# A change to a kernel

A Trainium2 kernel in raw Bass. Each change is traced through the code before it is run; then its result is given, and at the end why.

## The inputs

From the reference program:

~~~python
D_MODEL = 1024
BATCH = 1
SEQ = 512
DEPTH = 1
DEC_BATCH = 8
DEC_SEQ = 4
PAST_LEN = 4096
PAGE_SIZE = 128
SC_DIM = D_MODEL
SC_CONV_W = 3
SSD_EXPAND = 2
SSD_INNER = SSD_EXPAND * D_MODEL
SSD_HEADDIM = 64
SSD_HEADS = SSD_INNER // SSD_HEADDIM
SSD_GROUPS = 4
SSD_STATE = 128
SSD_CONV_W = 4
SSD_CONV_DIM = SSD_INNER + 2 * SSD_GROUPS * SSD_STATE
SSD_CHUNK = 128
MEM_LEN = 256
MEM_HEADS = 4
MEM_HEAD_DIM = D_MODEL // MEM_HEADS
MEM_DIM = MEM_HEADS * MEM_HEAD_DIM
N_BRANCHES = 3
IN_SIZES = (SC_DIM, SC_DIM, SC_DIM, SSD_INNER, SSD_CONV_DIM, SSD_HEADS, MEM_DIM, N_BRANCHES * D_MODEL)
IN_PROJ_DIM = 3 * SC_DIM + SSD_INNER + SSD_CONV_DIM + SSD_HEADS + MEM_DIM + N_BRANCHES * D_MODEL
N_EXP_GROUPS = 4
EXP_PER_GROUP = 8
N_EXPERTS = N_EXP_GROUPS * EXP_PER_GROUP
EXP_TOPK = 2
EXP_FF = 512
MOE_BLOCK = 128
ALPHA = (2 * DEPTH) ** 0.25
BETA = (8 * DEPTH) ** -0.25
LN_EPS = 1e-5
RMS_EPS = 1e-6
kernel_name = "hybrid_sconv_ssd_memxattn_hiermoe_deepnorm_step"
~~~

The reference program's inputs, by name, type and shape:

~~~text
x_prompt: float32 [1, 512, 1024]
x_sample: float32 [8, 4, 1024]
mem_prompt: float32 [1, 256, 1024]
cache_mem_k: float32 [1, 8, 256, 4, 256]
cache_mem_v: float32 [1, 8, 256, 4, 256]
state_sconv: float32 [1, 8, 2, 1024]
state_ssd_conv: float32 [1, 8, 3, 3072]
state_ssd: float32 [1, 8, 32, 64, 128]
w_in: float32 [1, 1024, 12320]
w_sconv: float32 [1, 3, 1024]
w_sconv_out: float32 [1, 1024, 1024]
w_ssd_conv: float32 [1, 4, 3072]
b_ssd_conv: float32 [1, 3072]
ssd_dt_bias: float32 [1, 32]
ssd_a_log: float32 [1, 32]
ssd_d: float32 [1, 32]
ssd_norm_w: float32 [1, 2048]
w_ssd_out: float32 [1, 2048, 1024]
w_mem_k: float32 [1, 1024, 1024]
w_mem_v: float32 [1, 1024, 1024]
w_mem_out: float32 [1, 1024, 1024]
w_o: float32 [1, 1024, 1024]
ln1_g: float32 [1, 1024]
ln1_b: float32 [1, 1024]
w_router_grp: float32 [1, 1024, 4]
b_router_grp: float32 [1, 4]
w_router_exp: float32 [1, 1024, 32]
b_router_exp: float32 [1, 32]
w_exp_in: float32 [1, 32, 1024, 1024]
w_exp_out: float32 [1, 32, 512, 1024]
ln2_g: float32 [1, 1024]
ln2_b: float32 [1, 1024]
~~~

## The kernel

This version passes the check below. Parts that the changes do not touch are left out, as marked.

~~~python
from contextlib import ExitStack, contextmanager
import concourse.bass as bass
from concourse import mybir
F32 = mybir.dt.float32
F32R = mybir.dt.float32r
I32 = mybir.dt.int32
U32 = mybir.dt.uint32
ALU = mybir.AluOpType
ACT = mybir.ActivationFunctionType
AX = mybir.AxisListType
ds = bass.ds
P = 128
D = 1024
KT = D // P
SEQ, NSEQ, LS = 512, 8, 4
SAMP = NSEQ * LS
T = SEQ + SAMP
HT = T // 2
TT = -(-T // P)
TPAD = TT * P
INNER, HEADS, HD, GROUPS, NS = 2048, 32, 64, 4, 128
HG = HEADS // GROUPS
GT = HG * HD // P
XT = INNER // P
CT = XT + 2 * GROUPS
CHUNKS = SEQ // P
MEM, MH, MHD = 256, 4, 256
NG, EPG, NE, FF = 4, 8, 32, 512
ALPHA = 2.0 ** 0.25
LN_EPS, RMS_EPS = 1e-5, 1e-6
SLAB = 1024
RING = 4
TMP = 576
UP3, UP4 = SEQ + 2 + NSEQ * (LS + 2), SEQ + 3 + NSEQ * (LS + 3)
N_X, N_S, N_Z, N_B, N_A, N_KV, N_M, N_O = 24, 32, 16, 24, 16, 16, 16, 8
DENSE = N_X + N_S + N_Z + N_B + N_A + N_KV + N_M + N_O
STEPS = GROUPS * CHUNKS
# ... lines 38 to 41 left out
ESLAB = 12
ERAW, ESPL = 12, 4
NB = NE + 1
OV0 = DENSE + NB * ESLAB
# ... lines 46 to 53 stand in the diff
    def done(self, ins):
        ins.then_inc(self.sem, 1)
        self.n += 1
        return ins
    def sync(self):
        self.eng.wait_ge(self.sem, self.n + self.shift)
    @contextmanager
    def loop(self, times, steps):
        start = self.n
        with self.eng.Fori(0, times) as i:
            self.shift = i * steps
            yield i
        assert self.n - start == steps, (self.n - start, steps)
        self.shift, self.n = 0, start + times * steps
def build(nc, A):
    with ExitStack() as ctx:
        at = [nc.sbuf_base + 31 & ~31]
        def place(name, shape, dt=F32, base=None):
            size = 4
            for s in shape[1:]:
                size *= s
            size = size + 31 & ~31
            where = at[0] if base is None else base
            if base is None:
                at[0] += size
            assert where + size <= nc.sbuf_usable_end, (name, where + size - nc.sbuf_usable_end)
            return nc.alloc_sbuf_tensor_at(name, shape, dt, offset=where)
# ... lines 81 to 84 left out
        def sem(name):
            return ctx.enter_context(nc.semaphore(name))
        ps = ctx.enter_context(nc.psum_tensor("ps", [P, 8, 512], F32))
        cst = place("cst", [P, CW])
# ... lines 89 to 91 left out
        acs_tok = place("acs_tok", [P, TT, HEADS])
        dte_tok = place("dte_tok", [P, TT, HEADS])
        dec = place("dec", [P, CHUNKS, HEADS])
        decs = place("decs", [P, NSEQ, HEADS])
        small = place("small", [P, 48])
# ... lines 97 to 99 left out
        normw = place("normw", [P, XT])
# ... lines 101 to 104 left out
        xh = place("xh", [P, KT, T], F32R, r_x)
        xl = place("xl", [P, KT, T], F32R, r_x + KT * T * 4)
        tmp_at = at[0]
        tmp = place("tmp", [P, RING, TMP])
# ... lines 109 to 111 left out
        r_m = region(KT * T * 4)
        merged = place("merged", [P, KT, T], F32, r_m)
        hT = place("hT", [P, 2, HG * HD], F32, r_m)
        bc = place("bc", [P, 2, HG, P], F32, r_m + 8192)
        r_v = at[0]
# ... lines 117 to 125 stand in the diff
        cvnew = place("cvnew", [P, CT, NSEQ + 1, 3], F32, t0 + 2304)
        xraw = place("xraw", [P, KT, TPAD], F32, r_m)
        wdt = place("wdt", [P, KT, HEADS], F32, t0 + 4896)
# ... lines 129 to 132 left out
        s0 = t0
        Ef = place("Ef", [P, 2, GT, P], F32, s0)
        xdt = place("xdt", [P, HG * HD], F32, s0 + 4096)
        xdtd = place("xdtd", [P, HG * HD], F32, s0 + 6144)
        btok = place("btok", [P, NS], F32, s0 + 8192)
# ... lines 138 to 163 stand in the diff
        mv = place("mv", [P, 2, D], F32, r_t)
        mmh = place("mmh", [P, KT, MEM], F32R, r_t + 8192)
        mml = place("mml", [P, KT, MEM], F32R, r_t + 16384)
# ... lines 167 to 223 left out
        x_in = [sem(f"x_in{i}") for i in range(4)]
        raw_in = [sem(f"raw_in{i}") for i in range(RING)]
        w_hi = sem("w_hi")
        w_lo = sem("w_lo")
        w_free = sem("w_free")
        evac = sem("evac")
        tmp_free = sem("tmp_free")
        dve_c, pool_c = sem("dve_c"), sem("pool_c")
        x_hi, x_lo = sem("x_hi"), sem("x_lo")
        dt_mm, dt_v, dt_a, acs_st = sem("dt_mm"), sem("dt_v"), sem("dt_a"), sem("acs_st")
        pads, silu_done = sem("pads"), sem("silu_done")
        bc_in, ef_in = [sem(f"bc_in{i}") for i in range(2)], [sem(f"ef_in{i}") for i in range(2)]
        pe_a, pe_b, seg, mexp, mready, xdtd_ready, grp_done = (
# ... lines 237 to 248 stand in the diff
                 "g_in0 g_in1 sc_out0 sc_out1 cur cur_ov fin_in0 fin_in1 gate_v gd_a f_mm f_v f_a f_sd f_p f_st ov_p on").split()
        Z = {n_: sem("z_" + n_) for n_ in names}
        eraw_in = [sem(f"eraw_in{i}") for i in range(ERAW)]
        S0, U0, n, u = {}, {}, 0, 0
        for name, slabs, units in (("X", N_X, 24), ("S", N_S, 32), ("Z", N_Z, 16), ("B", N_B, 16), ("A", N_A, 16),
                                   ("KV", N_KV, 0), ("M", N_M, 16), ("O", N_O, 0)):
            S0[name], U0[name] = n, u
            n, u = n + slabs, u + units
# ... lines 257 to 262 stand in the diff
            return 16 * (b // RING + 1) if i is None else i * (16 * k // RING) + 16 * (b // RING + 1)
        def prompt_sample(flat, pad):
            w = LS + pad
# ... lines 266 to 270 left out
        def _(sp_):
            def load(b, i=None, k=0):
                sp_.wait_ge(w_lo, ix(b + 1, i, k))
                src = A["slabs"][b] if i is None else A["slabs"][ds(ix(b, i, k), 1)].rearrange("o p n -> p (o n)")
                sp_.dma_start(raw[:, b % RING], src).then_inc(raw_in[b % RING], 16)
# ... lines 276 to 290 left out
            sp_.dma_start(cst[:], A["cst"]).then_inc(in_sem["cst"], 16)
            sp_.dma_start(wsc[:], A["wsc"]).then_inc(in_sem["conv"], 16)
            sp_.dma_start(sprev[:], A["sprev"]).then_inc(in_sem["conv"], 16)
            sp_.dma_start(normw[:], A["normw"]).then_inc(in_sem["norm"], 16)
# ... lines 295 to 312 left out
            def load_ef(it):
                g, c = divmod(it, CHUNKS)
                e = g * (CHUNKS - 1) + c - 1
                cols = A["acs"][HG * g:HG * g + HG, c * P:c * P + P].rearrange("(t two) l -> two t l", two=2)
                for half in range(2):
                    sp_.dma_start(Ef[HD * half:HD * half + HD, e % 2], cols[half].partition_broadcast(HD)).then_inc(ef_in[e % 2], 16)
            def spill(j):
# ... lines 320 to 328 left out
            for it in range(STEPS):
                b = S0["S"] + 2 * it
                if it + 2 < STEPS:
                    sp_.wait_ge(mexp, it + 1)
# ... lines 333 to 339 left out
                if it + 2 < STEPS and (it + 2) % CHUNKS:
                    sp_.wait_ge(grp_done, it + 1)
                    load_ef(it + 2)
                load(b + RING + 1)
# ... lines 344 to 372 stand in the diff
            sp_.dma_start(al[:].bitcast(F32), A["ald"].rearrange("k p t -> p k t")).then_inc(Z["a_in"], 16)
            sp_.dma_start(memraw[:], A["memT"]).then_inc(Z["mem_in"], 16)
            stream(S0["A"] + RING, N_A + N_KV, 4)
            sp_.wait_ge(Z["kv_a"], 1)
            sp_.dma_start(A["mk"].rearrange("(m p) d -> p m d", p=P), mk[:]).then_inc(stored, 16)
            sp_.wait_ge(Z["kv_a"], 2)
# ... lines 379 to 384 left out
            sp_.wait_ge(w_free, RING + S0["O"])
# ... lines 386 to 435 left out
            def rows(ap, t):
# ... lines 437 to 451 left out
        def _(pe):
            pe.sem_inc(w_free, RING)
            def slab_unit(b, ub, sh, sl, i=None, k=0, ku=0, first=True, last=True, koff=0):
                pe.wait_ge(w_lo, ix(b + RING + 1, i, k))
                if first:
                    pe.wait_ge(evac, ix(ub + 1, i, ku))
                s = b % RING
                for kk in range(KT):
                    col = slice(kk * P, kk * P + P)
                    for m, (w, x) in enumerate(((wh, sh), (wh, sl), (wl, sh))):
                        for half in range(2):
                            r = nc.tensor.matmul(ps[:, 2 * (ub % 2) + half, 0:HT], w[:, s, col],
                                                 x[:, koff + kk, half * HT:half * HT + HT],
                                                 start=first and kk == 0 and m == 0,
                                                 stop=last and kk == KT - 1 and m == 2)
                r.then_inc(w_free, 1)
# ... lines 468 to 488 left out
            pe.wait_ge(in_sem["cst"], 16)
# ... lines 490 to 513 left out
            for it in range(STEPS):
                g, c = divmod(it, CHUNKS)
                b, u, at_ = S0["S"] + 2 * it, U0["S"] + 2 * it, slice(c * P, c * P + P)
# ... lines 517 to 529 left out
                pe.wait_ge(mready, it + 1)
                pe.wait_ge(btok_ready, it + 1)
                for h in range(HG):
                    nc.tensor.matmul(ps[HD * (h % 2):HD * (h % 2) + HD, 6, (h // 2) * P:(h // 2) * P + P],
                                     xdt[:, h * HD:h * HD + HD], Mt[:, it % 2, h], start=True, stop=True)
# ... lines 535 to 588 stand in the diff
                        pe.wait_ge(Z["a_in"], 32)
                    src = (ah, al) if m >= 2 else (xh, xl)
                    slab_unit(S0["A"] + m, U0["A"] + m, *src, i, 4, 4)
            pe.wait_ge(evac, 2 + U0["M"])
            pe.wait_ge(Z["mem_lo"], 1)
            for what in range(2):
                if what:
                    pe.wait_ge(Z["kv_a"], 1)
# ... lines 597 to 817 left out
        def _(act):
            act.sem_inc(evac, 2)
            def split(b, i=None, k=0):
                act.wait_ge(raw_in[b % RING], fills(b, i, k))
                act.wait_ge(w_free, ix(b + 1, i, k))
                nc.scalar.activation(wh[:, b % RING], raw[:, b % RING], ACT.Copy).then_inc(w_hi, 1)
            def pair(ub):
                return ps[:, 2 * (ub % 2):2 * (ub % 2) + 2, 0:HT]
            def take(b, ub, i=None, k=0, ku=0):
                act.wait_ge(w_free, ix(b + RING + 1, i, k))
                act.wait_ge(tmp_free, ix(ub + 1, i, ku))
            def evacuate(b, ub, func, i=None, k=0, ku=0):
                take(b, ub, i, k, ku)
                nc.scalar.activation(tmp[:, ub % RING, 0:T].rearrange("p (h t) -> p h t", h=2), pair(ub), func).then_inc(evac, 1)
# ... lines 832 to 839 left out
            def conv_in(m, dst, first, i=None):
# ... lines 841 to 848 left out
                row = cv[:, m % 2]
# ... lines 850 to 875 left out
            def decays(it):
# ... lines 877 to 884 left out
                for h in range(HG):
                    r = nc.scalar.activation(Mt[:, it % 2, h], bc[:, it % 2, h], ACT.Relu, scale=-1.0,
                                             bias=acs_tok[:, c, g * HG + h:g * HG + h + 1])
# ... lines 888 to 912 left out
            for it in range(STEPS):
                b, k, r = S0["S"] + 2 * it, it // 4, 2 * (it % 4)
                act.wait_ge(pe_a, it + 1)
                nc.scalar.activation(btok[:], ps[:, 6, 0:P], ACT.Copy).then_inc(btok_ready, 1)
# ... lines 917 to 925 left out
                evacuate_s(r + 1, k)
                if it % 4 == 1:
# ... lines 928 to 965 stand in the diff
                split(b + 2)
                if m == 7:
                    act.wait_ge(Z["mem_in"], 16)
                    nc.scalar.activation(mmh[:], memraw[:], ACT.Copy).then_inc(Z["mem_hi"], 1)
            for what in range(2):
                for kk in range(KT):
                    split(S0["KV"] + KT * what + kk + 2)
                act.wait_ge(w_free, RING + S0["KV"] + KT * (what + 1))
                if what:
                    act.wait_ge(Z["mem_lo"], 1)
                for m in range(2):
                    r = nc.scalar.activation((mk, mv)[what][:, m].rearrange("p (h n) -> p h n", h=2), ps[:, 2 * m:2 * m + 2, :], ACT.Copy)
                r.then_inc(Z["kv_a"], 1)
# ... lines 979 to 982 left out
            def softmax(it):
# ... lines 984 to 986 left out
                nc.scalar.activation(prob[:, it % 2], ps[:, 4 + it % 2, 0:MEM], ACT.Exp, bias=stat[:, 1, it:it + 1],
                                     scale=MHD ** -0.5, accum_out=stat[:, 2, it:it + 1]).then_inc(Z["sm_exp"], 1)
# ... lines 989 to 1096 left out
            last = DENSE + KT + ESLAB * (NE - 1)
# ... lines 1098 to 1126 left out
        def _(pool):
            pool.wait_ge(in_sem["conv"], 64)
            with pool.Fori(0, CT // 4) as i:
                for m in range(4):
# ... lines 1131 to 1134 left out
                    pool.wait_ge(tmp_free, ix(m + 1, i, 4))
                    nc.gpsimd.tensor_copy(seqs[:, :, 0:3], cvprev[:, tile].rearrange("p o b l -> p (o b) l"))
                    nc.gpsimd.memset(slot[:, 0:3], 0.0).then_inc(pads, 1)
                    pool.wait_ge(evac, ix(m + 3, i, 4))
# ... lines 1139 to 1173 stand in the diff
            p_.sync()
            pool.dma_start(A["vtab"].rearrange("(b s) o -> b (s o)", s=P), vinit[:]).then_inc(Z["tab_st"], 16)
            pool.wait_ge(w_free, RING + DENSE)
# ... lines 1177 to 1197 left out
                pool.sem_inc(Z["on"], 1)
# ... lines 1199 to 1207 left out
                pool.sem_inc(Z["on"], 1)
# ... lines 1209 to 1232 left out
                    pool.sem_inc(Z["on"], 1)
# ... lines 1234 to 1240 left out
                    pool.sem_inc(Z["on"], 1)
# ... lines 1242 to 1250 left out
        def _(dve):
# ... lines 1252 to 1256 left out
            def low(b, i=None, k=0):
                dve.wait_ge(w_hi, ix(b + 1, i, k))
                s = b % RING
                v.tensor_tensor(wl[:, s], raw[:, s], wh[:, s].bitcast(F32), ALU.subtract).then_inc(w_lo, 1)
# ... lines 1261 to 1273 left out
                dve.wait_ge(in_sem["cst"], 16)
# ... lines 1275 to 1338 left out
            def conv_a(j):
# ... lines 1340 to 1345 left out
                row, w_ = vrow[:, 0:n_], lambda k: wsc[:, j, k:k + 1]
# ... lines 1347 to 1359 left out
            def product_a(j):
                ub = triple(j)[2]
                t_, w = tmp[:, ub % RING], LS + 2
# ... lines 1363 to 1373 left out
            for it in range(STEPS):
                g, c = divmod(it, CHUNKS)
                s, b, k, at_ = it % 2, S0["S"] + 2 * it, it // 4, slice(c * P, c * P + P)
                of8 = lambda t_: t_[:, c, g * HG:g * HG + HG].unsqueeze(2).to_broadcast([P, HG, HD])
# ... lines 1378 to 1392 left out
                tiles, h3 = xs[:, g * GT:g * GT + GT, at_], as8(hT[:, g % 2])
                intra = ps[:, 6, :].rearrange("p (j t) -> p j t", j=GT)
                if c:
# ... lines 1396 to 1404 left out
                    v.tensor_tensor(h3, h3, as8(ps[:, 4, :]), ALU.add).then_inc(grp_done, 1)
                else:
# ... lines 1407 to 1411 left out
                    v.tensor_copy(h3, as8(ps[:, 4, :])).then_inc(grp_done, 1)
                low(b + 3)
                if it % 4 == 1:
                    product_a(2 * k)
                if it % 4 == 2:
                    conv_a(2 * k + 1)
# ... lines 1418 to 1496 stand in the diff
                if m % 4 >= 2:
                    dve.wait_ge(evac, u + 3)
                    g_, y_ = tmp[:, m % 4 - 2, 0:T], tmp[:, m % 4, 0:T]
# ... lines 1500 to 1503 left out
                if m % 4 == 3:
                    c_.sync()
                    dve.sem_inc(tmp_free, 4)
                if m == 8:
                    dve.wait_ge(Z["mem_hi"], 1)
                    v.tensor_tensor(mml[:], memraw[:], mmh[:].bitcast(F32), ALU.subtract).then_inc(Z["mem_lo"], 1)
# ... lines 1510 to 1512 left out
            v.tensor_copy(mkT[:].rearrange("p (a f) m -> p a (f m)", a=4), ps[:, 4:8, :]).then_inc(Z["mkT_v"], 1)
# ... lines 1514 to 1564 left out
            for t in range(TT):
                n = min(P, T - t * P)
                row = x1[0:n, t, 0:512]
# ... lines 1568 to 1687 left out
            def h_low(n_, i=None, k=0):
                dve.wait_ge(Z["hT_hi"], ix(n_ + 1, i, k))
                v.tensor_tensor(hTl[:].rearrange("p k q -> p (k q)"), ps[:, 4, :], hTh[:].rearrange("p k q -> p (k q)").bitcast(F32),
                                ALU.subtract).then_inc(Z["hT_lo"], 1)
            def y_out(n_, s, bend, i=None, k=0, kb=0, fill=None):
                dve.wait_ge(w_free, ix(RING + bend + 1, i, kb))
                if fill is not None or n_ >= 2:
                    dve.wait_ge(Z[f"sc_out{s}"], fill if fill is not None else ix(16 * (n_ // 2), i, 16))
                v.tensor_copy(yb[:, s, 512:1024], ps[:, 6, :]).then_inc(Z["y_ev1"], 1)
            for b in range(3):
# ... lines 1698 to 1704 stand in the diff
                elow(DENSE + b)
            hidden(0)
# ... lines 1707 to 1724 left out
            last = DENSE + KT + ESLAB * (NE - 1)
# ... lines 1726 to 1769 left out
def kernel(**inputs):
# ... lines 1771 to 1773 left out
    I = {k: np.asarray(v)[0] if np.asarray(v).ndim and k not in ("x_prompt", "x_sample", "mem_prompt") else np.asarray(v)
# ... lines 1775 to 1778 left out
    def cols(w):
        return w.reshape(w.shape[0] // P, P, *w.shape[1:]).transpose(1, 0, *range(2, w.ndim + 1))
    w = I["w_in"]
    o_b, o_c, o_x, o_z = 0, D, 2 * D, 3 * D
# ... lines 1783 to 1785 left out
    o_g = o_q + D
    def pick(a, m):
        return tiles(w[:, a:a + m])
    def mix(*lists):
        return [t for group in zip(*lists) for t in group]
    b_in = [tiles(I["w_ssd_out"][h * D:(h + 1) * D]) for h in range(2)]
# ... lines 1792 to 1794 left out
    scanned, gated = [], []
    for k in range(0, KT, 2):
# ... lines 1797 to 1803 stand in the diff
    x = np.concatenate([I["x_prompt"].reshape(SEQ, D), I["x_sample"].reshape(SAMP, D), np.zeros((TPAD - T, D), np.float32)])
    conv = lambda a: np.concatenate([a[..., INNER:], a[..., :INNER]], -1)
    tri = np.triu(np.ones((P, P), np.float32))
    same = np.kron(np.eye(NSEQ, dtype=np.float32), np.ones((LS, LS), np.float32))
    cst = np.zeros((P, CW), np.float32)
    cst[:, C_ID:C_ID + P] = np.eye(P)
    cst[:, C_TRI:C_TRI + P] = tri
# ... lines 1811 to 1816 stand in the diff
    cst[:, C_IOTA:C_IOTA + NE] = NE - np.arange(NE)
    cst[:, C_E128:C_E128 + NE] = P * np.arange(NE)
# ... lines 1819 to 1840 left out
    A, arrays = {}, {}
    for name, a in ins.items():
        arrays["in_" + name] = np.ascontiguousarray(a)
        A[name] = nc.dram_tensor("in_" + name, a.shape, mybir.dt.from_np(a.dtype), kind="ExternalInput").ap()
    for name, shape in SHAPES.items():
        A[name] = nc.dram_tensor("out_" + name, shape, F32, kind="ExternalOutput").ap()
    A["acs"] = nc.dram_tensor("acs_dram", (HEADS, T), F32).ap()
# ... lines 1848 to 1865 left out
~~~

## The check

Each version is built for the chip and then run in the instruction-level simulator with its race detector on. The run must end, and the outputs must be finite and agree with the reference within bounds. A version can fail by a data race, a semaphore race, a deadlock, NaN or inf, wrong values, a read of memory that it has not written, or a refusal by the build. The simulator fills memory that was never written with NaN and refuses most reads of bytes that still belong to an earlier tile. The race detector takes semaphore waits and drains, with what follows from them, as order. Queue order serves between TensorE's matmuls and transposes, except in the row-tile case below; on another engine it does not order a compute instruction's write after an earlier compute instruction's read, whatever the distance. It also counts as data races, when nothing orders them, two engines on one PSUM bank and 32-partition quadrant, reads included; two matmuls from different row tiles of one tiling mode into one bank and quadrant; and two Pool instructions in which different Q7 cores both read or both write the same 16 partitions, the cores being counted from each operand's start partition. A wait on an engine's compute instruction covers its earlier compute instructions. Most reads of SBUF or PSUM bytes last written under another tensor's name are refused, padding included.

## Change 1, to the kernel above

~~~diff
--- before.py
+++ after.py
@@ -46,8 +46,8 @@
 SKIP = 1 << 20
 C_ID, C_TRI, C_STRI, C_SUF, C_ONE = 0, 128, 256, 384, 512
 C_STRIS, C_SUFS, C_BM, C_IOTA, C_E128, C_TOK, C_G = 640, 672, 704, 712, 744, 776, 786
-C_OB, C_VAL = 790, 798
-CW = 800
+C_OB, C_VAL, C_MEAN = 790, 798, 800
+CW = 928
 class Count:
     def __init__(self, eng, sem):
         self.eng, self.sem, self.n, self.shift = eng, sem, 0, 0
@@ -117,9 +117,9 @@
         at[0] += KT * T * 4
         r_hi = region(XT * T * 4)
         xs = place("xs", [P, XT, T], F32, r_hi)
-        yh = place("yh", [P, XT, T], F32R, r_hi)
+        yl = place("yl", [P, XT, T], F32R, r_hi)
         r_t = at[0]
-        yl = place("yl", [P, XT, T], F32R, r_t)
+        yh = place("yh", [P, XT, T], F32R, r_t)
         BC = place("BC", [P, 2 * GROUPS, T], F32, r_t)
         t0 = r_t + 2 * GROUPS * T * 4
         cvprev = place("cvprev", [P, CT, NSEQ, 3], F32, t0)
@@ -138,26 +138,24 @@
         cbm = place("cbm", [P, P], F32, s0 + 8704)
         Mt = place("Mt", [P, 2, HG, P], F32, s0 + 9216)
         yt = place("yt", [P, GT, P], F32, s0 + 17408)
-        stg_s = place("stg_s", [P, GT + 1, SAMP], F32, s0)
-        M_s = place("M_s", [SAMP, HG, SAMP], F32, s0 + 1280)
-        bc_s = place("bc_s", [SAMP, HEADS, SAMP], F32, s0 + 3328)
-        xdt_s = place("xdt_s", [SAMP, HG * HD], F32, s0 + 7424)
-        E_s = place("E_s", [P, XT, SAMP], F32, s0 + 9472)
-        cbm_s = place("cbm_s", [SAMP, SAMP], F32, s0 + 11520)
-        xdtd_s = place("xdtd_s", [SAMP, GROUPS, HG * HD], F32, s0 + 11776)
-        btok_s = place("btok_s", [SAMP, GROUPS * NS], F32, s0 + 19968)
-        btok_m = place("btok_m", [SAMP, 2, GROUPS * NS], F32, s0)
-        ysb = place("ysb", [P, XT, SAMP], F32, s0 + 4096)
-        scr = place("scr", [P, XT, SAMP], F32, s0 + 7424)
+        ssum = place("ssum", [P, GROUPS, T], F32, r_t)
+        xdtd_s = place("xdtd_s", [SAMP, GROUPS, HG * HD], F32, r_t + 4 * GROUPS * T)
+        M_s = place("M_s", [SAMP, HEADS, SAMP], F32, s0)
+        E_s = place("E_s", [P, XT, SAMP], F32, s0 + 4096)
+        xdt_s = place("xdt_s", [SAMP, HG * HD], F32, s0 + 6144)
+        btok_s = place("btok_s", [SAMP, GROUPS * NS], F32, s0 + 8192)
+        btok_m = place("btok_m", [SAMP, 2, GROUPS * NS], F32, s0 + 10240)
+        cbm_s = place("cbm_s", [SAMP, SAMP], F32, s0 + 14336)
+        BCs = place("BCs", [P, 2 * GROUPS, SAMP], F32, s0 + 14464)
+        zs = place("zs", [P, XT, SAMP], F32, s0 + 15488)
+        ysb = place("ysb", [P, XT, SAMP], F32, s0 + 17536)
         hs = [place(f"hs{i}", [P, HEADS * HD], F32, r_m + 8192 * i) for i in range(2)]
         at[0] = s0 + 20480
         up = place("up", [P, UP3])
+        scr = place("scr", [P, XT, SAMP], F32, s0 + 20480)
         vrow = place("vrow", [P, UP3], F32, r_m + 4096)
         cv = place("cv", [P, 2, TMP], F32, r_v + 3072)
-        sq = place("sq", [P, GT, T], F32, r_m)
-        yn = place("yn", [P, 2, T], F32, r_m + 4 * GT * T)
-        ssum = place("ssum", [P, T], F32, r_m + 4 * (GT + 2) * T)
-        rst = place("rst", [P, T], F32, r_m + 4 * (GT + 3) * T)
+        rst = place("rst", [P, GROUPS, T], F32, tmp_at)
         ah = place("ah", [P, KT, T], F32R, r_hi)
         al = place("al", [P, KT, T], F32R, r_hi + 4 * KT * T)
         memraw = place("memraw", [P, KT, MEM], F32, r_t)
@@ -237,12 +235,12 @@
             sem("pe_a"), sem("pe_b"), sem("seg"), sem("mexp"), sem("mready"), sem("xdtd_ready"), sem("grp_done"))
         btok_ready = sem("btok_ready")
         stored = sem("stored")
-        sm_in, sa, sb_, sst_in, sst_pe, sst_mul, sst_add, sst_out = (
-            sem("sm_in"), sem("sa"), sem("sb_"), [sem("sst_in0"), sem("sst_in1")], sem("sst_pe"), sem("sst_mul"),
+        sm_in, sa, sb_, sst_in, sst_pe, sst_add, sst_out = (
+            sem("sm_in"), sem("sa"), sem("sb_"), [sem("sst_in0"), sem("sst_in1")], sem("sst_pe"),
             sem("sst_add"), [sem("sst_out0"), sem("sst_out1")])
         dt_v1, sst_y, sm_btok = sem("dt_v1"), sem("sst_y"), sem("sm_btok")
-        s_stg, s_grp, s_e = sem("s_stg"), sem("s_grp"), sem("s_e")
-        names = ("sq_done ss_done rms_mm rms_a yn_ready yh_done yl_done prod ah_done al_done spill a_in mem_in mem_hi mem_lo kv_a mkT_mm mkT_v "
+        s_free, s_bc = sem("s_free"), sem("s_bc")
+        names = ("z_prod sq_done ss_done rms_mm rst_ln rst_done yn_ready yh_done yl_done prod ah_done al_done spill a_in mem_in mem_hi mem_lo kv_a mkT_mm mkT_v "
                  "kv_st kvb_in0 kvb_in1 sc_mm sm_neg sm_exp sm_p pt_mm pt_a o_mm o_hi o_lo s_sT kvb_used "
                  "mg_t mg_a mg_v xt_in ln_in o_bank o_tile xpre ln_sd ln_mul ln_add x1_st tr_mm tr_a lg_mm r1_v r1_a r2_v rank_mm nov_v "
                  "nov_mm slot_v tab_st scat vload gi_v xT_mm xg_hi xg_lo sil h_v hT_mm hT_hi hT_lo y_ev0 y_ev1 "
@@ -257,6 +255,7 @@
         ident = cst[:, C_ID:C_ID + P]
         tri = cst[:, C_TRI:C_TRI + P]
         ones = cst[:, C_ONE:C_ONE + P]
+        mean = cst[:, C_MEAN:C_MEAN + P]
         def ix(b, i=None, k=0):
             return b if i is None else i * k + b
         def fills(b, i=None, k=0):
@@ -344,29 +343,33 @@
             spill(KT - 1)
             store_h(GROUPS - 1)
             cols = A["acs"][:, SEQ:T]
-            sp_.dma_start(bc_s[:], cols.partition_broadcast(SAMP)).then_inc(sm_in, 16)
+            sp_.dma_start(M_s[:], cols.partition_broadcast(SAMP)).then_inc(sm_in, 16)
             for half in range(2):
                 sp_.dma_start(E_s[HD * half:HD * half + HD],
                               cols.rearrange("(t two) l -> two t l", two=2)[half].partition_broadcast(HD)
                               ).then_inc(sm_in, 16)
             sp_.dma_start(A["snew"], snew[:]).then_inc(stored, 16)
             sp_.wait_ge(stored, 96)
-            for b in range(NSEQ):
+            def load_h(b):
                 if b >= 2:
                     sp_.wait_ge(sst_out[b % 2], 16 * (b // 2))
                 sp_.dma_start(hs[b % 2][:], A["h0"][b]).then_inc(sst_in[b % 2], 16)
-                if b >= 1:
-                    sp_.wait_ge(sst_add, b)
-                    sp_.dma_start(A["h_sample"][b - 1], hs[(b - 1) % 2][:]).then_inc(sst_out[(b - 1) % 2], 16)
-            sp_.wait_ge(sst_add, NSEQ)
-            sp_.dma_start(A["h_sample"][NSEQ - 1], hs[(NSEQ - 1) % 2][:]).then_inc(sst_out[(NSEQ - 1) % 2], 16)
-            for b in range(2):
-                sp_.wait_ge(sst_out[b], 16 * NSEQ // 2)
+            def store_hs(b):
+                sp_.wait_ge(sst_add, GROUPS * (b + 1))
+                sp_.dma_start(A["h_sample"][b], hs[b % 2][:]).then_inc(sst_out[b % 2], 16)
+            load_h(0)
+            load_h(1)
+            for z in range(N_Z):
+                load(S0["Z"] + RING + z)
+                if 6 <= z < 6 + NSEQ:
+                    store_hs(z - 6)
+                if 7 <= z < 5 + NSEQ:
+                    load_h(z - 5)
             def stream(first, count, k):
                 with sp_.Fori(0, count // k) as i:
                     for m in range(k):
                         load(first + m, i, k)
-            stream(S0["Z"] + RING, N_Z + N_B, 4)
+            stream(S0["B"] + RING, N_B, 4)
             sp_.wait_ge(Z["spill"], 32 * KT)
             sp_.wait_ge(w_free, RING + S0["A"])
             sp_.dma_start(ah[:].bitcast(F32), A["ahd"].rearrange("k p t -> p k t")).then_inc(Z["a_in"], 16)
@@ -535,54 +538,71 @@
                 pe.wait_ge(xdtd_ready, it + 1)
                 nc.tensor.matmul(ps[:, 4, :], btok[:], xdtd[:], start=True, stop=True).then_inc(pe_b, 1)
                 slab_unit(b + 1, u + 1, xh, xl)
-            for g in range(GROUPS):
-                pe.wait_ge(s_stg, g + 1)
-                if g == 0:
-                    pe.wait_ge(grp_done, STEPS)
-                else:
-                    pe.wait_ge(mready, CHUNKS * GROUPS + g)
-                    pe.wait_ge(btok_ready, CHUNKS * GROUPS + g)
+            def sample_in(g):
+                if g:
+                    pe.wait_ge(s_free, g)
                 for j in range(GT):
-                    nc.tensor.transpose(ps[0:SAMP, 4, j * P:j * P + P], stg_s[:, j], ident)
-                nc.tensor.transpose(ps[0:SAMP, 5, 0:P], stg_s[:, GT], ident)
-                nc.tensor.matmul(ps[0:SAMP, 5, P:P + SAMP], stg_s[:, GT], BC[:, GROUPS + g, SEQ:T], start=True, stop=True
-                                 ).then_inc(sa, 1)
-                pe.wait_ge(mready, CHUNKS * GROUPS + g + 1)
+                    nc.tensor.transpose(ps[0:SAMP, 4, j * P:j * P + P], xs[:, g * GT + j, SEQ:T], ident)
+                nc.tensor.transpose(ps[0:SAMP, 5, 0:P], BCs[:, g], ident)
+                nc.tensor.matmul(ps[0:SAMP, 5, P:P + SAMP], BCs[:, g], BCs[:, GROUPS + g], start=True, stop=True).then_inc(sa, 1)
+            def sample_out(g):
+                pe.wait_ge(mready, STEPS + g + 1)
                 for h in range(HG):
                     col = (g * GT + h // 2) * SAMP
                     r = nc.tensor.matmul(ps[HD * (h % 2):HD * (h % 2) + HD, 6, col:col + SAMP],
-                                         xdt_s[:, h * HD:h * HD + HD], M_s[:, h], start=True, stop=True)
+                                         xdt_s[:, h * HD:h * HD + HD], M_s[:, g * HG + h], start=True, stop=True)
                 r.then_inc(sb_, 1)
-            pe.wait_ge(xdtd_ready, CHUNKS * GROUPS + GROUPS)
-            pe.wait_ge(evac, 2 + U0["Z"])
-            for b in range(NSEQ):
+            def state_y(b):
                 pe.wait_ge(sst_in[b % 2], 16 * (b // 2 + 1))
                 for j in range(XT):
                     r = nc.tensor.matmul(ps[:, 7, j * SAMP + LS * b:j * SAMP + LS * b + LS], hs[b % 2][:, j * P:j * P + P],
-                                     BC[:, GROUPS + j // GT, SEQ + LS * b:SEQ + LS * b + LS], start=True, stop=True)
+                                         BCs[:, GROUPS + j // GT, LS * b:LS * b + LS], start=True, stop=True)
                 r.then_inc(sst_y, 1)
+            def state_add(b, g):
+                n_ = GROUPS * b + g
                 pe.wait_ge(sm_btok, b + 1)
-                if b:
-                    pe.wait_ge(sst_add, b)
-                for g in range(GROUPS):
-                    r = nc.tensor.matmul(ps[:, g, :], btok_m[:, b % 2, g * NS:g * NS + NS], xdtd_s[:, g], start=True, stop=True)
-                r.then_inc(sst_pe, 1)
-            pe.wait_ge(sst_add, NSEQ)
-            with pe.Fori(0, N_Z // 4) as i:
-                for m in range(4):
-                    slab_unit(S0["Z"] + m, U0["Z"] + m, xh, xl, i, 4, 4)
-                pe.wait_ge(Z["ss_done"], ix(2, i, 1))
-                for half in range(2):
-                    r = nc.tensor.matmul(ps[:, 4 + half, 0:HT], ones, ssum[:, half * HT:half * HT + HT], start=True, stop=True)
-                r.then_inc(Z["rms_mm"], 1)
-            with pe.Fori(0, 2) as i:
-                for m in range(4):
-                    b, u = S0["B"] + 3 * m, U0["B"] + 2 * m
-                    slab_unit(b, u, xh, xl, i, 12, 8)
-                    if m == 0:
-                        pe.wait_ge(Z["yl_done"], XT)
-                    slab_unit(b + 1, u + 1, yh, yl, i, 12, 8, last=False)
-                    slab_unit(b + 2, u + 1, yh, yl, i, 12, 8, first=False, koff=KT)
+                if n_ >= 2:
+                    pe.wait_ge(sst_add, n_ - 1)
+                nc.tensor.matmul(ps[:, 4 + g % 2, :], btok_m[:, b % 2, g * NS:g * NS + NS], xdtd_s[:, g], start=True, stop=True
+                                 ).then_inc(sst_pe, 1)
+            def z_unit(z):
+                slab_unit(S0["Z"] + z, U0["Z"] + z, xh, xl)
+            z_unit(0)
+            pe.wait_ge(grp_done, STEPS)
+            pe.wait_ge(s_bc, 1)
+            sample_in(0)
+            for g in range(GROUPS):
+                z_unit(g + 1)
+                sample_out(g)
+                if g + 1 < GROUPS:
+                    sample_in(g + 1)
+            pe.wait_ge(xdtd_ready, STEPS + GROUPS)
+            for b in range(NSEQ):
+                state_y(b)
+                state_add(b, 0)
+                state_add(b, 1)
+                z_unit(GROUPS + 1 + b)
+                state_add(b, 2)
+                state_add(b, 3)
+            for z in range(GROUPS + 1 + NSEQ, N_Z):
+                z_unit(z)
+            def mean_square(g, bank):
+                pe.wait_ge(tmp_free, RING + U0["Z"] + GT * (g + 1))
+                nc.tensor.matmul(ps[:, bank, :], mean, ssum[:, g, 0:SEQ], start=True, stop=True).then_inc(Z["rms_mm"], 1)
+            for g in range(3):
+                mean_square(g, 4 + g)
+            for j in range(KT):
+                slab_unit(S0["B"] + j, U0["B"] + j, xh, xl)
+                if j == 0:
+                    pe.wait_ge(Z["rst_ln"], 1)
+                    mean_square(3, 4)
+                    pe.wait_ge(Z["ss_done"], 1)
+                    nc.tensor.matmul(ps[:, 7, 0:GROUPS * SAMP], mean, ssum[:, :, SEQ:T], start=True, stop=True).then_inc(Z["rms_mm"], 1)
+            pe.wait_ge(Z["yl_done"], XT)
+            for j in range(KT):
+                b, u = S0["B"] + KT + 2 * j, U0["B"] + KT + j
+                slab_unit(b, u, yh, yl, last=False)
+                slab_unit(b + 1, u, yh, yl, first=False, koff=KT)
             with pe.Fori(0, N_A // 4) as i:
                 for m in range(4):
                     if m == 2:
@@ -928,38 +948,53 @@
                     high_a(2 * k)
             act.wait_ge(Z["spill"], 32 * KT)
             act.wait_ge(sm_in, 48)
-            nc.scalar.activation(E_s[:], E_s[:], ACT.Exp).then_inc(s_e, 1)
-            for g in range(GROUPS):
-                act.wait_ge(seg, STEPS + g + 1)
-                nc.scalar.activation(M_s[:], M_s[:], ACT.Exp).then_inc(mexp, 1)
-            act.wait_ge(s_grp, 1)
+            nc.scalar.activation(E_s[:], E_s[:], ACT.Exp)
+            act.wait_ge(seg, STEPS + 1)
+            nc.scalar.activation(M_s[:], M_s[:], ACT.Exp).then_inc(mexp, 1)
+            act.wait_ge(s_bc, 1)
+            def square(z):
+                act.wait_ge(Z["z_prod"], z + 1)
+                out = tmp[:, z % RING, 0:SEQ] if z % GT else ssum[:, z // GT, 0:SEQ]
+                nc.scalar.activation(out, xs[:, z, 0:SEQ], ACT.Square).then_inc(Z["sq_done"], 1)
+            for z in range(N_Z):
+                b, u = S0["Z"] + z, U0["Z"] + z
+                take(b, u)
+                nc.scalar.activation(zs[:, z], pair(u)[:, 1, HT - SAMP:HT], ACT.Silu)
+                nc.scalar.activation(tmp[:, z % RING, 0:T].rearrange("p (h t) -> p h t", h=2), pair(u), ACT.Silu).then_inc(evac, 1)
+                split(b + 2)
+                if z:
+                    square(z - 1)
+            def high_y(j):
+                act.wait_ge(Z["yn_ready"], j + 1)
+                nc.scalar.activation(yh[:, j], xs[:, j], ACT.Copy).then_inc(Z["yh_done"], 1)
+            def log_rms(g, bank):
+                act.wait_ge(Z["rms_mm"], g + 1)
+                nc.scalar.activation(rst[:, g, 0:SEQ], ps[:, bank, :], ACT.Ln, bias=small[:, 40:41]).then_inc(Z["rst_ln"], 1)
+            square(N_Z - 1)
+            act.wait_ge(tmp_free, RING + U0["Z"] + N_Z)
+            for g in range(3):
+                log_rms(g, 4 + g)
             for b in range(2):
                 act.wait_ge(sst_out[b], 16 * NSEQ // 2)
-            with act.Fori(0, N_Z // 4) as i:
-                act.wait_ge(Z["ss_done"], ix(1, i, 1))
-                for m in range(4):
-                    b, u = S0["Z"] + m, U0["Z"] + m
-                    evacuate(b, u, ACT.Silu, i, 4, 4)
-                    split(b + 2, i, 4)
-                    act.wait_ge(tmp_free, ix(u + RING + 1, i, 4))
-                    nc.scalar.activation(sq[:, m], xs[:, ds(ix(m, i, 4), 1)].rearrange("p o t -> p (o t)"), ACT.Square
-                                         ).then_inc(Z["sq_done"], 1)
-                act.wait_ge(Z["rms_mm"], ix(1, i, 1))
-                nc.scalar.activation(rst[:].rearrange("p (h t) -> p h t", h=2), ps[:, 4:6, 0:HT], ACT.Sqrt,
-                                     bias=small[:, 40:41], scale=1.0 / (GT * P)).then_inc(Z["rms_a"], 1)
-                for j in range(GT):
-                    act.wait_ge(Z["yn_ready"], ix(j + 1, i, 4))
-                    act.sem_inc(Z["on"], 1)
-                    nc.scalar.activation(yh[:, ds(ix(j, i, 4), 1)].rearrange("p o t -> p (o t)"), yn[:, j % 2], ACT.Copy
-                                         ).then_inc(Z["yh_done"], 1)
-            with act.Fori(0, 2) as i:
-                for m in range(4):
-                    b, u = S0["B"] + 3 * m, U0["B"] + 2 * m
-                    evacuate(b, u, ACT.Sigmoid, i, 12, 8)
-                    split(b + 2, i, 12)
-                    split(b + 3, i, 12)
-                    evacuate(b + 2, u + 1, ACT.Copy, i, 12, 8)
-                    split(b + 4, i, 12)
+            for j in range(KT):
+                b, u = S0["B"] + j, U0["B"] + j
+                act.wait_ge(w_free, b + RING + 1)
+                nc.scalar.activation(merged[:, j].rearrange("p (h t) -> p h t", h=2), pair(u), ACT.Sigmoid).then_inc(evac, 1)
+                split(b + 2)
+                if j == 0:
+                    log_rms(3, 4)
+                    act.wait_ge(Z["rms_mm"], 5)
+                    nc.scalar.activation(rst[:, :, SEQ:T], ps[:, 7, 0:GROUPS * SAMP].rearrange("p (g t) -> p g t", g=GROUPS), ACT.Ln,
+                                         bias=small[:, 40:41]).then_inc(Z["rst_ln"], 1)
+                    act.wait_ge(Z["rst_ln"], 5)
+                    nc.scalar.activation(rst[:], rst[:], ACT.Exp, scale=-0.5).then_inc(Z["rst_done"], 1)
+                for t in range(XT * (j - 1) // (KT - 1) if j else 0, XT * j // (KT - 1)):
+                    high_y(t)
+            for j in range(KT):
+                b, u = S0["B"] + KT + 2 * j, U0["B"] + KT + j
+                split(b + 2)
+                evacuate(b + 1, u, ACT.Copy)
+                split(b + 3)
             for m in range(N_A):
                 b, u = S0["A"] + m, U0["A"] + m
                 evacuate(b, u, ACT.Copy if m % 4 >= 2 else ACT.Sigmoid)
@@ -1139,35 +1174,7 @@
                     new = cvnew[:, tile].rearrange("p o b l -> p (o b) l")
                     nc.gpsimd.tensor_copy(new[:, 0], slot[:, SEQ:SEQ + 3])
                     nc.gpsimd.tensor_copy(new[:, 1:NSEQ + 1], seqs[:, :, LS:w]).then_inc(pads, 1)
-            pool.wait_ge(grp_done, STEPS)
-            for g in range(GROUPS):
-                if g:
-                    pool.wait_ge(sa, g)
-                nc.gpsimd.tensor_copy(stg_s[:, 0:GT], xs[:, g * GT:g * GT + GT, SEQ:T])
-                nc.gpsimd.tensor_copy(stg_s[:, GT], BC[:, g, SEQ:T]).then_inc(s_stg, 1)
-            pool.wait_ge(btok_ready, CHUNKS * GROUPS + GROUPS)
-            pool.wait_ge(sb_, GROUPS)
-            pool.wait_ge(mready, CHUNKS * GROUPS + GROUPS)
-            for b in range(NSEQ):
-                if b >= 2:
-                    pool.wait_ge(sst_pe, b - 1)
-                nc.gpsimd.tensor_scalar(btok_m[:, b % 2], btok_s[:], cst[0:SAMP, C_BM + b:C_BM + b + 1], 1.0, ALU.mult, ALU.mult
-                                        ).then_inc(sm_btok, 1)
-                pool.wait_ge(sst_y, b + 1)
-                h3 = hs[b % 2][:].rearrange("p (h d) -> p h d", h=HEADS)
-                nc.gpsimd.tensor_tensor(h3, h3, decs[:, b].unsqueeze(2).to_broadcast([P, HEADS, HD]), ALU.mult).then_inc(sst_mul, 1)
             p_ = Count(pool, pool_c)
-            pool.sem_inc(Z["ss_done"], 1)
-            with p_.loop(N_Z // 4, 2) as i:
-                pool.wait_ge(Z["sq_done"], ix(2, i, 4))
-                p_.done(nc.gpsimd.tensor_tensor(ssum[:], sq[:, 0], sq[:, 1], ALU.add))
-                for m in (2, 3):
-                    pool.wait_ge(Z["sq_done"], ix(m + 1, i, 4))
-                    p_.sync()
-                    r = nc.gpsimd.tensor_tensor(ssum[:], ssum[:], sq[:, m], ALU.add)
-                    if m == 2:
-                        p_.done(r)
-                r.then_inc(Z["ss_done"], 1)
             pool.wait_ge(w_free, RING + S0["O"])
             p_.done(nc.gpsimd.memset(vinit[:], SKIP))
             p_.done(nc.gpsimd.memset(vidx[:, NBLK:NBLK + 1], SKIP))
@@ -1418,79 +1425,114 @@
                 if it % 4 == 3:
                     low_a(2 * k + 1)
                     dve.sem_inc(tmp_free, 2)
+            c_.done(v.memset(small[:, 40:41], RMS_EPS))
+            c_.done(v.memset(small[:, 41:42], LN_EPS))
             dve.wait_ge(grp_done, STEPS)
+            v.tensor_copy(BCs[:], BC[:, :, SEQ:T]).then_inc(s_bc, 1)
             dve.wait_ge(sm_in, 48)
-            for g in range(GROUPS):
+            c_.done(v.tensor_tensor(M_s[:], M_s[:], acs_tok[0:SAMP, CHUNKS].unsqueeze(2).to_broadcast([SAMP, HEADS, SAMP]), ALU.subtract))
+            c_.sync()
+            v.tensor_scalar(M_s[:], M_s[:], 0.0, None, ALU.min).then_inc(seg, 1)
+            def z_product(z):
+                dve.wait_ge(evac, 2 + U0["Z"] + z + 1)
+                v.tensor_tensor(xs[:, z, 0:SEQ], xs[:, z, 0:SEQ], tmp[:, z % RING, 0:SEQ], ALU.mult).then_inc(Z["z_prod"], 1)
+            def z_sum(z):
+                dve.wait_ge(Z["sq_done"], z + 1)
+                if z % GT:
+                    row = ssum[:, z // GT, 0:SEQ]
+                    if z % GT > 1:
+                        dve.wait_ge(tmp_free, RING + U0["Z"] + z)
+                    v.tensor_tensor(row, row, tmp[:, z % RING, 0:SEQ], ALU.add).then_inc(tmp_free, 1)
+                else:
+                    dve.sem_inc(tmp_free, 1)
+            def mask(b):
+                if b >= 2:
+                    dve.wait_ge(sst_pe, GROUPS * (b - 1))
+                v.tensor_scalar(btok_m[:, b % 2], btok_s[:], cst[0:SAMP, C_BM + b:C_BM + b + 1], None, ALU.mult).then_inc(sm_btok, 1)
+            def sample(g):
+                of8 = lambda t_: t_[0:SAMP, CHUNKS, g * HG:g * HG + HG].unsqueeze(2).to_broadcast([SAMP, HG, HD])
                 dve.wait_ge(sa, g + 1)
                 if g:
                     dve.wait_ge(sb_, g)
-                as8 = lambda ap: ap.rearrange("p (h d) -> p h d", h=HG)
-                of8 = lambda t_: t_[0:SAMP, CHUNKS, g * HG:g * HG + HG].unsqueeze(2).to_broadcast([SAMP, HG, HD])
+                    dve.wait_ge(xdtd_ready, STEPS + g)
                 c_.done(v.tensor_tensor(as8(xdt_s[:]), as8(ps[0:SAMP, 4, :]), of8(dt_tok), ALU.mult))
-                v.tensor_copy(btok_s[:, g * NS:g * NS + NS], ps[0:SAMP, 5, 0:P]).then_inc(btok_ready, 1)
+                c_.done(v.tensor_copy(btok_s[:, g * NS:g * NS + NS], ps[0:SAMP, 5, 0:P]))
                 c_.done(v.tensor_tensor(cbm_s[:], ps[0:SAMP, 5, P:P + SAMP], cst[0:SAMP, C_STRIS:C_STRIS + SAMP], ALU.mult))
-                for h in range(HG):
-                    r = v.tensor_scalar(M_s[:, h], bc_s[:, g * HG + h], acs_tok[0:SAMP, CHUNKS, g * HG + h:g * HG + h + 1], 0.0,
-                                        ALU.subtract, ALU.min)
-                r.then_inc(seg, 1)
-                c_.sync()
+                c_.sync()
+                dve.sem_inc(s_free, 1)
+                dve.wait_ge(mexp, STEPS + 1)
+                rows = M_s[:, g * HG:g * HG + HG]
+                v.tensor_tensor(rows, rows, cbm_s[:].unsqueeze(1).to_broadcast([SAMP, HG, SAMP]), ALU.mult).then_inc(mready, 1)
                 v.tensor_tensor(as8(xdtd_s[:, g]), as8(xdt_s[:]), of8(dte_tok), ALU.mult).then_inc(xdtd_ready, 1)
-                dve.wait_ge(mexp, CHUNKS * GROUPS + g + 1)
-                v.tensor_tensor(M_s[:], M_s[:], cbm_s[:].unsqueeze(1).to_broadcast([SAMP, HG, SAMP]), ALU.mult).then_inc(mready, 1)
+            def add_state(b, g):
+                dve.wait_ge(sst_pe, GROUPS * b + g + 1)
+                part = hs[b % 2][:, g * HG * HD:(g + 1) * HG * HD]
+                v.tensor_tensor(part, part, ps[:, 4 + g % 2, :], ALU.add).then_inc(sst_add, 1)
+            low(S0["Z"] + 2)
+            for g in range(GROUPS):
+                sample(g)
+                low(S0["Z"] + g + 3)
+                z_product(g)
+                if g:
+                    z_sum(g - 1)
+            mask(0)
             for b in range(NSEQ):
-                dve.wait_ge(sst_pe, b + 1)
-                dve.wait_ge(sst_mul, b + 1)
-                v.tensor_tensor(hs[b % 2][:].rearrange("p (g n) -> p g n", g=GROUPS), hs[b % 2][:].rearrange("p (g n) -> p g n", g=GROUPS),
-                                ps[:, 0:GROUPS, :], ALU.add).then_inc(sst_add, 1)
+                z = GROUPS + 1 + b
+                h3 = hs[b % 2][:].rearrange("p (h d) -> p h d", h=HEADS)
+                dve.wait_ge(sst_y, b + 1)
+                c_.done(v.tensor_tensor(h3, h3, decs[:, b].unsqueeze(2).to_broadcast([P, HEADS, HD]), ALU.mult))
+                c_.sync()
+                add_state(b, 0)
+                add_state(b, 1)
+                low(S0["Z"] + z + 2)
+                z_product(z - 1)
+                z_sum(z - 2)
+                if b + 1 < NSEQ:
+                    mask(b + 1)
+                add_state(b, 2)
+                add_state(b, 3)
             as16 = lambda ap: ap.rearrange("p (j t) -> p j t", j=XT)
             xsmp = xs[:, :, SEQ:T]
-            dve.wait_ge(s_e, 1)
             dve.wait_ge(sb_, GROUPS)
             c_.done(v.tensor_tensor(ysb[:], as16(ps[:, 7, :]), E_s[:], ALU.mult))
             c_.done(v.tensor_tensor(scr[:], xsmp, dskip[:].unsqueeze(2).to_broadcast([P, XT, SAMP]), ALU.mult))
             c_.sync()
             c_.done(v.tensor_tensor(ysb[:], ysb[:], scr[:], ALU.add))
             c_.sync()
-            v.tensor_tensor(xsmp, ysb[:], as16(ps[:, 6, :]), ALU.add).then_inc(s_grp, 1)
-            c_.done(v.memset(small[:, 40:41], RMS_EPS))
-            c_.done(v.memset(small[:, 41:42], LN_EPS))
-            dve.wait_ge(s_grp, 1)
+            c_.done(v.tensor_tensor(ysb[:], ysb[:], as16(ps[:, 6, :]), ALU.add))
+            for z in range(GROUPS + 1 + NSEQ, N_Z):
+                low(S0["Z"] + z + 2)
+                z_product(z - 1)
+                z_sum(z - 2)
+            low(S0["B"] + 2)
+            z_product(N_Z - 1)
             c_.sync()
-            with c_.loop(N_Z // 4, 1) as i:
-                for m in range(4):
-                    b, u = S0["Z"] + m, U0["Z"] + m
-                    tile = xs[:, ds(ix(m, i, 4), 1)].rearrange("p o t -> p (o t)")
-                    dve.wait_ge(evac, ix(u + 3, i, 4))
-                    v.tensor_tensor(tile, tile, tmp[:, m % RING, 0:T], ALU.mult).then_inc(tmp_free, 1)
-                    low(b + 2, i, 4)
-                dve.wait_ge(Z["rms_a"], ix(1, i, 1))
-                dve.wait_ge(tmp_free, ix(U0["Z"] + 4 + RING, i, 4))
-                c_.done(v.reciprocal(rst[:], rst[:]))
-                c_.sync()
-                def norm_low(j):
-                    dve.wait_ge(Z["yh_done"], ix(j + 1, i, 4))
-                    tile = yh[:, ds(ix(j, i, 4), 1)].rearrange("p o t -> p (o t)").bitcast(F32)
-                    v.tensor_tensor(yl[:, ds(ix(j, i, 4), 1)].rearrange("p o t -> p (o t)"), yn[:, j % 2], tile, ALU.subtract
-                                    ).then_inc(Z["yl_done"], 1)
-                for j in range(GT):
-                    at_ = ds(ix(j, i, 4), 1)
-                    if j >= 2:
-                        dve.wait_ge(Z["yl_done"], ix(j - 1, i, 4))
-                    v.scalar_tensor_tensor(yn[:, j % 2], xs[:, at_].rearrange("p o t -> p (o t)"), normw[:, at_], rst[:],
-                                           ALU.mult, ALU.mult).then_inc(Z["yn_ready"], 1)
-                    if j:
-                        norm_low(j - 1)
-                norm_low(GT - 1)
-                dve.wait_ge(Z["yl_done"], ix(GT, i, 4))
-            with c_.loop(2, 0) as i:
-                for m in range(4):
-                    b, u = S0["B"] + 3 * m, U0["B"] + 2 * m
-                    low(b + 2, i, 12)
-                    low(b + 3, i, 12)
-                    dve.wait_ge(evac, ix(u + 4, i, 8))
-                    v.tensor_tensor(merged[:, ds(ix(m, i, 4), 1)].rearrange("p o t -> p (o t)"), tmp[:, 2 * m % RING, 0:T],
-                                    tmp[:, (2 * m + 1) % RING, 0:T], ALU.mult).then_inc(tmp_free, 2)
-                    low(b + 4, i, 12)
+            c_.done(v.tensor_tensor(xsmp, ysb[:], zs[:], ALU.mult))
+            c_.sync()
+            c_.done(v.tensor_tensor(scr[:], xsmp, xsmp, ALU.mult))
+            c_.sync()
+            v.tensor_reduce(ssum[:, :, SEQ:T], scr[:].rearrange("p (g j) t -> p g t j", g=GROUPS), AX.X, ALU.add).then_inc(Z["ss_done"], 1)
+            z_sum(N_Z - 2)
+            z_sum(N_Z - 1)
+            def low_y(j):
+                dve.wait_ge(Z["yh_done"], j + 1)
+                v.tensor_tensor(yl[:, j], xs[:, j], yh[:, j].bitcast(F32), ALU.subtract).then_inc(Z["yl_done"], 1)
+            for j in range(1, KT):
+                low(S0["B"] + j + 2)
+                dve.wait_ge(Z["rst_done"], 1)
+                for t in range(XT * (j - 1) // (KT - 1), XT * j // (KT - 1)):
+                    v.scalar_tensor_tensor(xs[:, t], xs[:, t], normw[:, t:t + 1], rst[:, t // GT], ALU.mult, ALU.mult
+                                           ).then_inc(Z["yn_ready"], 1)
+                    if t:
+                        low_y(t - 1)
+            low_y(XT - 1)
+            dve.sem_inc(tmp_free, KT)
+            for j in range(KT):
+                b, u = S0["B"] + KT + 2 * j, U0["B"] + KT + j
+                low(b + 2)
+                dve.wait_ge(evac, u + 3)
+                v.tensor_tensor(merged[:, j], merged[:, j], tmp[:, u % RING, 0:T], ALU.mult).then_inc(tmp_free, 1)
+                low(b + 3)
             for m in range(N_A):
                 b, u = S0["A"] + m, U0["A"] + m
                 low(b + 2)
@@ -1698,7 +1740,7 @@
                 elow(DENSE + b)
                 if b == 2:
                     dve.wait_ge(Z["vload"], 16)
-                    dve.wait_ge(pool_c, 3 + 4 * 2)
+                    dve.wait_ge(pool_c, 3)
                     v.tensor_scalar(gidx[:], vidx[:], 1, None, ALU.logical_shift_right).then_inc(Z["gi_v"], 1)
             x_low(0, 0)
             for b in range(3, KT + 3):
@@ -1797,7 +1839,7 @@
         scanned += [sc[k], sx[k], sb[k], sc[k + 1], sx[k + 1], sb[k + 1], sq_[k], sq_[k + 1]]
         gated += [ga[k], ga[k + 1], ya[k], ya[k + 1]]
     stream = [*pick(o_xbc + INNER, 2 * GROUPS * NS), *pick(o_xbc, INNER),
-              *scanned, *pick(o_z, INNER), *mix(pick(o_g + D, D), b_in[0], b_in[1]),
+              *scanned, *pick(o_z, INNER), *pick(o_g + D, D), *mix(b_in[0], b_in[1]),
               *gated, *chunks(I["w_mem_k"]), *chunks(I["w_mem_v"]),
               *mix(pick(o_g + 2 * D, D), tiles(I["w_mem_out"])), *wo]
     assert len(stream) == DENSE
@@ -1811,6 +1853,7 @@
     cst[:, C_STRI:C_STRI + P] = np.triu(np.ones((P, P)), 1)
     cst[:, C_SUF:C_SUF + P] = np.tril(np.ones((P, P)), -1)
     cst[:, C_ONE:C_ONE + P] = 1
+    cst[:, C_MEAN:C_MEAN + P] = 1 / (GT * P)
     cst[:SAMP, C_STRIS:C_STRIS + SAMP] = tri[:SAMP, :SAMP] * same
     cst[:SAMP, C_SUFS:C_SUFS + SAMP] = np.tril(np.ones((SAMP, SAMP)), -1) * same
     cst[:SAMP, C_BM:C_BM + NSEQ] = np.kron(np.eye(NSEQ), np.ones((LS, 1)))
~~~

### Trace

1. Hunks in order.
 - Constants: `C_MEAN` at 800, `CW` 928.
 - Placement: `yl` moves to `r_hi` (over `xs`), `yh` to `r_t` (over `BC` and the scan scratch).
 - Scratch: `ssum`, `xdtd_s` over `BC`; `M_s`, `E_s`, `BCs`, `zs`, `ysb` from `s0`; `scr` over `up`; `rst` over `tmp`.
 - Semaphores: `sst_mul`, `s_stg`, `s_grp`, `s_e`, `rms_a` go; `s_free`, `s_bc`, `z_prod`, `rst_ln`, `rst_done` come.
 - SP: Z slab loads are interleaved with `load_h`/`store_hs`.
 - PE: Z units are interleaved with the sample work (banks 4 to 7), then the mean squares, gates and B outputs.
 - ACT: unrolled Z loop with squares; then Ln/Exp, gates into `merged`, `high_y`.
 - Pool: sample and sum work removed; the `pool_c` wait becomes 3.
 - DVE: takes all of that over. Host: slab order and the mean matrix.

2. Placement. `BC` holds 8*544*4 = 17408 bytes. `ssum` takes 8704 and `xdtd_s` 8192, ending at 16896. From `s0`: `M_s` 0–4096, `E_s` –6144, `xdt_s` –8192, `btok_s` –10240, `btok_m` –14336, `cbm_s` –14464, `BCs` –15488, `zs` –17536, `ysb` –19584. `scr` starts at 20480 and its 2048 bytes fit in `up` (562*4 = 2248). `yh` ends at `s0` + 17408. No overlap exists among names live together.

3. Does writing `BCs` or `xdtd_s` harm `BC` or `Mt`? `BCs` lies in `Mt` buffer 1. DVE first does `dve.wait_ge(grp_done, STEPS)`, whose increments follow the PE matmuls that read `Mt`. `xdtd_s` is written only after `sa`, and PE reached `sa` after `pe.wait_ge(s_bc, 1)`, so the `BCs` read is over. ACT also waits `s_bc` before it writes `zs` or `ssum`. Those waits close it.

4. Banks. `sample_in(g+1)` waits `s_free`, given after `c_.sync()`. `state_add` with n_ >= 2 waits `sst_add` >= n_ - 1, so the same-parity bank's reader has finished. For `mean_square(0, 4)`, could `add_state(7, 2)` still read bank 4? `z_unit(15)` needs `w_lo` for slab Z+15, and that `low` stands after `add_state(7, 3)` on DVE; closed. `mean_square(3, 4)` waits `rst_ln` 1, after ACT has read bank 4.

5. `yl` over `xs`: `v.tensor_tensor(yl[:, j], xs[:, j], yh[:, j].bitcast(F32), ...)` writes the very elements it reads, after `yh_done` j+1, so ACT has read `xs[:, j]`. PE waits `yl_done` 16. `rst` over `tmp` is written after `tmp_free` RING+U0Z+16; `tmp` is reused only after `dve.sem_inc(tmp_free, KT)`, which follows the wait on `yh_done` 16, itself after all `rst` reads.

6. SP against hs. z=6 loads Z+10 and then waits `sst_add` 4. DVE needs only Z+7 by then, loaded at z=3. z=7 stores hs1 and loads h0[2] after `sst_out0` 16. z=12 loads h0[7]; z=13 stores the last. There is no cycle here.

7. First Z trips. Slabs Z and Z+1 were made low in the scan (`low(b + 3)` at it=15). ACT z=0 takes unit 0 and splits Z+2; DVE `low(S0["Z"] + 2)` follows. ACT z=1 splits Z+3 before `square(0)`, and DVE does `low(Z+3)` before `z_product(0)`, so both advance. Middle trip, b=0: `low(Z+7)` needs ACT z=5, whose take needs `tmp_free` RING+U0Z+2, met by `z_sum(1)` at g=2. That advances too.

8. Is `dve.sem_inc(tmp_free, 1)` in `z_sum(12)` able to pass the pending add of `z_sum(11)`? Between them stand waits on `w_hi`, `evac` and `sq_done` 13, none of which requires that add, and no `c_.sync()`. ACT's take for z=15 wants RING+U0Z+12, which is meant to say that `z_sum(11)` is done. The Trainium skill's PSUM page says that an increment on a sequencer instruction is not a completion signal. For 4 and 8 the `c_.sync()` in the b loop intervenes. Whether the detector covers earlier DVE work by this increment is not shown, so this remains a possible race only.

9. The end of the Z stage on ACT. For z = 0..15 `split(b + 2)` covers Z+2 to Z+17. N_Z = 16, so the last is B+1. After the loop stand `square(N_Z - 1)`, `act.wait_ge(tmp_free, RING + U0["Z"] + N_Z)`, three `log_rms` and the `sst_out` waits. Only then does the gate loop's j=0 run `split(b + 2)`, which is B+2.

10. The same end on DVE. `low` covers Z+2, then Z+3..Z+6, Z+7..Z+14 over b, then Z+15, Z+16, Z+17 over z = 13..15. Next come `low(S0["B"] + 2)` and `z_product(N_Z - 1)`. `low` does `dve.wait_ge(w_hi, ix(b + 1, i, k))`, so it asks for `w_hi` >= B+3.

11. How far is `w_hi` then? Each split adds one, and splits through B+1 give B+2. Is there an offset that lends one more? The removed code paired `split(b + 2, i, 4)` with `low(b + 2, i, 4)` trip by trip under the same b+1 count, and no printed line seeds `w_hi` (the initial increments shown are on `w_free` and `evac`). So B+3 needs the split in the gate loop.

12. Who releases that split? ACT stands at `square(15)`: `act.wait_ge(Z["z_prod"], 16)`. The sixteenth `z_prod` comes from `z_product(15)`, which DVE issues only after `low(S0["B"] + 2)`. The earlier products are 0..3 in the g loop, 4..11 in the b loop and 12..14 in the last loop, 15 in all. ACT waits for DVE and DVE for ACT. Even without `square(15)`, ACT's `tmp_free` wait needs `z_sum(14)` and `z_sum(15)`, which also follow that `low`. Both engines run their streams in order, so no schedule escapes.

13. Could PE or SP break it? SP has only raw loads to give, and `w_hi` is incremented only by ACT's splits. PE can finish Z 15 and B 0, and then stands at the `tmp_free` wait of a mean square or at `w_lo`. Neither supplies `z_prod` or `w_hi`.

14. Remaining places. The `pool_c` wait of 3 drops the removed loop's 4*2 counts, which agrees. The host order, gates then pairs of output slabs, matches `S0["B"] + KT + 2 * j`. `mean` is 1/512 for GT*P = 512. `rst_ln` reaches 3+1+1 = 5, as waited.

15. Ranking. The ACT/DVE cycle at the last Z unit is certain on every schedule. The `z_sum(12)` increment is only possibly a race. The forecast is that the kernel hangs there, with DVE at `w_hi` B+3 and ACT at `z_prod` 16.

Verdict before the run: it deadlocks (chance of passing: 4 in 100).

### Result

The version failed with a semaphore race.

~~~text
SemaphoreRace: PE (I-4894) waits for semaphore $116 tmp_free >= 72, which can be met by DVE (I-11767) (incremented it to 72) and also by DVE (I-11773) (incremented it to 73): on hardware the wait may pass after either.
~~~

## Trying a fix

Step 8 names it: 72 is the inc of `z_sum(11)`'s add, 73 the bare `dve.sem_inc(tmp_free, 1)` of `z_sum(12)`, and PE's wait is `mean_square(2, 6)`. The increment must wait for the add. The cycle of steps 9 to 12 is mended too.

~~~diff
--- before.py
+++ after.py
@@ -1445,4 +1445,6 @@
                     v.tensor_tensor(row, row, tmp[:, z % RING, 0:SEQ], ALU.add).then_inc(tmp_free, 1)
                 else:
+                    if z:
+                        dve.wait_ge(tmp_free, RING + U0["Z"] + z)
                     dve.sem_inc(tmp_free, 1)
             def mask(b):
@@ -1505,5 +1507,4 @@
                 z_product(z - 1)
                 z_sum(z - 2)
-            low(S0["B"] + 2)
             z_product(N_Z - 1)
             c_.sync()
@@ -1515,4 +1516,5 @@
             z_sum(N_Z - 2)
             z_sum(N_Z - 1)
+            low(S0["B"] + 2)
             def low_y(j):
                 dve.wait_ge(Z["yh_done"], j + 1)
~~~

The new wait asks for 72 before 73 is given, so the later increment is ordered after the counted add; it also guards z = 4 and 8. With `low(S0["B"] + 2)` after `z_sum(15)`, ACT gets `z_prod` 16 and `tmp_free` 76 before it splits B+2, and PE needs that slab only at its third gate unit. The counts stay the same. The main risk is a fault in the later, so far unreached part or in left-out lines. Chance of passing: 77 in 100.

The patched version passed the check.

The run confirms that the patched version has neither the race nor a hang; it was not run on a chip. The patch cures the fault. The added wait decides only at z = 12, since the b loop's `c_.sync()` already covers 4 and 8. What it gives up is `low(S0["B"] + 2)` ahead of the last Z product and the sample tail. No hunk was tested alone, so no run proves that the reorder was needed.

## Why change 1 failed

The deciding rule is that an increment which a wait did not count, but which could meet it in place of one that it counted, is safe only when it is ordered after that wait or after the increments that it counted. `sq_done` 13 gives neither order here. By the Trainium skill's PSUM page, a sequencer instruction's increment does not show that earlier work is complete.

Before the change every `tmp_free` increment of the Z stage was a `.then_inc` on a DVE product, so none could pass unfinished work. By that page a chip could be harmed too: the mean-square matmul could read an incomplete sum (not run).

The trace in hindsight. Step 8 found the two increments and the missing sync, then left them as "a possible race only" because detector coverage was "not shown". The check takes waits and drains as order, and a bare `sem_inc` is neither. Step 8 also tested only ACT's `take` and never worked out `mean_square` with g = 2, which needs the same count.

Step 13 is false about where PE stands in the hang: PE can finish "B 0", but it then stops at `pe.wait_ge(Z["rst_ln"], 1)`, ahead of the `tmp_free` wait of `mean_square(3, 4)`, and not at that wait or at `w_lo`. `for g in range(3): mean_square(g, 4 + g)` comes before the B units, and DVE has raised `tmp_free` to 74 by `z_sum(13)`, before its `low(S0["B"] + 2)`. PE therefore meets the racing wait before any hang, so the ranking in step 15 put the wrong fault first.

The ACT/DVE cycle of steps 9 to 12 follows from the printed lines, though no run shows it. The patched version lacks it: there `low(S0["B"] + 2)` follows `z_sum(N_Z - 1)`.

To carry over. Where one semaphore gets both completion increments and bare `sem_inc` calls from an engine, work out every waiter's value and check that a wait or an explicit drain stands before each bare increment, covering the completion increment ahead of it. Before ranking a hang first, check whether such a wait is reached earlier.
